# A change to a kernel

A Trainium2 kernel in raw Bass. Each change is traced through the code before it is run; then its result is given, and at the end why.

## The inputs

From the reference program:

~~~python
D_MODEL = 1024
BATCH = 1
SEQ = 1024
DEPTH = 2
DEC_BATCH = 1
DEC_SEQ = 64
PAST_LEN = 256
CHUNK = 64
N_MIXERS = 2
N_LRU_LAYERS = (DEPTH + 1) // 2
N_RWKV_LAYERS = DEPTH // 2
LRU_WIDTH = D_MODEL
LRU_BLOCKS = 8
LRU_BLOCK_DIM = LRU_WIDTH // LRU_BLOCKS
LRU_CONV = 4
LRU_C = 8.0
RWKV_HEAD = 64
RWKV_HEADS = D_MODEL // RWKV_HEAD
DECAY_LORA = 64
AAA_LORA = 64
GATE_LORA = 128
D_FF = 3 * D_MODEL
FFN_CONV = 3
RMS_EPS = 1e-6
GN_EPS = 64e-5
kernel_name = 'hybrid_rglru_rwkv7_convffn_stream_step'
~~~

The reference program's inputs, by name, type and shape:

~~~text
x_prompt: float32 [1, 1024, 1024]
x_sample: float32 [1, 64, 1024]
state_lru_conv: float32 [1, 1, 3, 1024]
state_lru_h: float32 [1, 1, 1024]
state_rwkv_shift: float32 [1, 1, 1024]
state_rwkv_wkv: float32 [1, 1, 16, 64, 64]
state_ffn_conv: float32 [2, 1, 2, 6144]
norm_mix: float32 [2, 1024]
norm_ffn: float32 [2, 1024]
norm_final: float32 [1024]
lru_w_x: float32 [1, 1024, 1024]
lru_b_x: float32 [1, 1024]
lru_w_y: float32 [1, 1024, 1024]
lru_b_y: float32 [1, 1024]
lru_conv_w: float32 [1, 4, 1024]
lru_conv_b: float32 [1, 1024]
lru_ga_w: float32 [1, 8, 128, 128]
lru_ga_b: float32 [1, 8, 128]
lru_gx_w: float32 [1, 8, 128, 128]
lru_gx_b: float32 [1, 8, 128]
lru_lambda: float32 [1, 1024]
lru_w_out: float32 [1, 1024, 1024]
lru_b_out: float32 [1, 1024]
rw_mu: float32 [1, 6, 1024]
rw_w_r: float32 [1, 1024, 1024]
rw_w_k: float32 [1, 1024, 1024]
rw_w_v: float32 [1, 1024, 1024]
rw_w_o: float32 [1, 1024, 1024]
rw_w0: float32 [1, 1024]
rw_w1: float32 [1, 1024, 64]
rw_w2: float32 [1, 64, 1024]
rw_a0: float32 [1, 1024]
rw_a1: float32 [1, 1024, 64]
rw_a2: float32 [1, 64, 1024]
rw_g1: float32 [1, 1024, 128]
rw_g2: float32 [1, 128, 1024]
rw_k_k: float32 [1, 1024]
rw_k_a: float32 [1, 1024]
rw_r_k: float32 [1, 16, 64]
rw_ln_w: float32 [1, 1024]
rw_ln_b: float32 [1, 1024]
ffn_w_up: float32 [2, 1024, 6144]
ffn_conv_w: float32 [2, 3, 6144]
ffn_conv_b: float32 [2, 6144]
ffn_w_down: float32 [2, 3072, 1024]
~~~

## The kernel

This version passes the check below. Parts that the changes do not touch are left out, as marked.

~~~python
from contextlib import ExitStack
import numpy as np
import concourse.bass as bass
from concourse import mybir
ALU = mybir.AluOpType
ACT = mybir.ActivationFunctionType
F32 = mybir.dt.float32
F32R = mybir.dt.float32r
P = 128
D = 1024
KT = D // P
SEQ, DEC = 1024, 64
# ... lines 13 to 20 left out
CHUNK = 64
NCH = (SEQ + DEC) // CHUNK
PACK = NCH * CHUNK
SUMW = PACK // 4
HEADS = 2
# ... lines 26 to 28 left out
BATCHES = [(0, 6), (6, 12), (12, 17)]
NB = len(BATCHES)
JOBS = KT * NB
BW = 6 * CHUNK
# ... lines 33 to 48 left out
C_ONES, C_BD, C_MG = 0, 128, 256
C_LV = 384
# ... lines 51 to 58 left out
    def at(self, name, n):
        unit = 16 if name.startswith("dma_") else 1
        n += name in PRIMED
        assert n > 0, name
        per = self.per.get(name, 0) if self.turn is not None else 0
        return self.sems[name], self.turn * (unit * per) + unit * n if per else unit * n
    def next(self, name, k=1):
        self.n[name] = self.n.get(name, 0) + k
        return self.at(name, self.n[name])
    def own(self):
        return self.at(self.latest, self.n[self.latest])
    def made(self, name, n=None):
        self.n[name] = self.n.get(name, 0) + 1 if n is None else n
        self.latest = name
        return self.sems[name], 16 if name.startswith("dma_") else 1
# ... lines 74 to 93 left out
M_PROJ = M_N2 + 1
M_OUT = M_PROJ + 2 + 6 * KT
# ... lines 96 to 99 left out
def lows(name, rows):
    both = (rows - ALONE) // 2
    return both + ALONE if name == "h_lo1" else both
# ... lines 103 to 111 left out
def build(nc, io):
    ctx = ExitStack()
    with ctx:
        base = -(-nc.sbuf_base // 64) * 64
        def at(name, shape, offset, dt=F32):
            return nc.alloc_sbuf_tensor_at(name, [P] + shape, dt, offset=base + offset)
# ... lines 118 to 138 left out
        CO = at("CO", [C_LV], o); o += C_LV * 4
# ... lines 140 to 149 left out
        assert o + base <= nc.sbuf_usable_end, (o + base, nc.sbuf_usable_end)
        o = h_at
        AR = at("AR", [NCH, 2, CHUNK], o); o += NCH * 512
        G = at("G", [NCH, HEADS, 3 * CHUNK], o); o += NCH * 1536
        MT = at("MT", [NCH, CHUNK], o); o += PACK * 4
        UV = at("UV", [NCH, HEADS, CHUNK], o); o += NCH * 512
        RA = at("RA", [NCH, 2, CHUNK], o); o += NCH * 512
        W = at("W", [6, CHUNK], o); o += BW * 4
        RT = at("RT", [6, CHUNK], o); o += BW * 4
        PT = at("PT", [6, CHUNK], o); o += BW * 4
        M = at("M", [6, CHUNK], o); o += BW * 4
        B = at("B", [6, CHUNK], o); o += BW * 4
        NN = at("NN", [2, 6, CHUNK], o); o += 2 * BW * 4
        NI = at("NI", [6, CHUNK], o); o += BW * 4
        assert o <= p_at
# ... lines 165 to 170 left out
        assert o <= t_at
# ... lines 172 to 178 left out
        X2 = at("X2", [PACK], o); o += PACK * 4
        X3 = at("X3", [PACK], o); o += PACK * 4
        assert o <= w_at
# ... lines 182 to 185 left out
        SCAN = at("SCAN", [BW], o); o += BW * 4
# ... lines 187 to 190 left out
        assert o <= c_at, (o, c_at)
        PS = ctx.enter_context(nc.psum_tensor("PS", [P, 8, 512], F32))
        ACC = [PS[:, 0:3, 0:CW], PS[:, 3:6, 0:CW]]
        PAIR = PS[:, 3:5, :].rearrange("p b c -> p (b c)")
        def sum_parts(m):
            spare = 3 * (m % 2) + 2
            return [(PS[:, spare, CW:CW + COLS - 1024], 1024, COLS), (PS[:, 6, :], 0, 512), (PS[:, 7, :], 512, 1024)]
        names = """raw_in dma_w0 dma_w1 dma_vec dma_const dma_x0 dma_x1 dma_x2 dma_x3 dma_x4 dma_x5 dma_x6 dma_x7 dma_gw0 dma_gw1 dma_fp0 dma_fp1 dma_fs0 dma_fs1
            dma_spill0 dma_spill1 dma_spill2 dma_lr0 dma_lr1 dma_lr2 dma_lr3 dma_lr4 dma_in0 dma_in1 dma_in2 dma_pq0 dma_pq1 dma_pq2 dma_pair dma_sin dma_const2 dma_state
            dma_m0 dma_m1 dma_m2 dma_load0 dma_load1 dma_load2 dma_load3
            dma_y0 dma_y1 dma_st
# ... lines 202 to 208 stand in the diff
        sems = {n: ctx.enter_context(nc.semaphore(n)) for n in names}
        def vec(name, k):
            c = VAT[name] + k
            return V[:, c:c + 1]
        ONES, MG = CO[:, 0:P], CO[:, C_MG:C_MG + P]
        HALF = [slice(0, CHUNK), slice(CHUNK, P)]
# ... lines 215 to 244 left out
        def _(sp):
# ... lines 246 to 257 left out
            sp.dma_start(CO[:, :], io["consts"][:, 0:C_LV]).then_inc(*t.made("dma_const"))
# ... lines 259 to 313 left out
            for name in ("h_lo", "h_lo1"):
                sp.wait_ge(*t.at(name, lows(name, 6 * KT)))
            sp.wait_ge(*t.at("dma_spill0", 6))
            for b in range(NB):
                for tile, j in ((KK, 4), (LW, 0), (AA, 1), (RR, 3)):
                    load(b, 0, tile, j, f"dma_in{b}")
            sp.wait_ge(*t.at("acc_ready", M_OUT - 1))
# ... lines 321 to 327 left out
            sp.wait_ge(*t.at("acc_ready", M_OUT))
            weight(W_OUT)
            weight(W_OUT + 1)
            for b, count in enumerate(SPILLS):
                sp.wait_ge(*t.at(f"dma_spill{b}", count))
            def result(k):
# ... lines 334 to 339 stand in the diff
                    sp.wait_ge(*t.at("k_g", 8 * (job + 2)))
                    sp.wait_ge(*t.at("k_bonus", job + 2))
                    for tile, j in ((LW, 0), (KK, 4), (AA, 1), (RR, 3), (VV, 5)):
                        load(b, f, tile, j, f"dma_in{b}")
                if 0 <= job < JOBS:
                    f, b = divmod(job, NB)
# ... lines 346 to 348 left out
                    if b == NB - 1:
                        sp.dma_start(SIN[:, :], io["wkv"][f]).then_inc(*t.made("dma_sin"))
                if job == JOBS - 1:
                    sp.wait_ge(*t.at("m_clear", 1))
                    for b in range(NB):
                        sp.wait_ge(*t.at(f"dma_m{b}", KT - 1))
                    for k in range(4):
                        result(k)
# ... lines 357 to 362 stand in the diff
                        sp.wait_ge(*t.next("k_s", NCH))
                        for q in range(2):
                            dst = io["wkv_out"][q][f]
                            sp.dma_start(dst, SE[q][:, :]).then_inc(*t.made("dma_state"))
            for job in range(-1, JOBS - 2):
# ... lines 368 to 379 stand in the diff
            ffn(1, W_FFN2, KT + 2 * FT)
            for cols in (WIDE, LAST):
                for k in range(KT):
                    sp.wait_ge(*t.next("y_dve"))
# ... lines 384 to 388 left out
        def _(act):
# ... lines 390 to 394 left out
            def w_hi(n, ready):
# ... lines 396 to 400 left out
                run(WH[n % 2][:, :, :], RAW[n % 2][:, :, :], ACT.Copy, "w_hi")
# ... lines 402 to 405 left out
            def norm(m, source, n=None, weights=None):
# ... lines 407 to 415 left out
                run(DV[:, 13, 0:1], CO[:, 0:1], ACT.Ln, "primed")
# ... lines 417 to 422 left out
            def scaled_hi(k, name):
                run(HH[:, k, :], X[:, k, :], ACT.Copy, "h_hi", scale=vec(name, k))
            def inverse_root(m, out):
# ... lines 426 to 430 left out
                run(out[:, 0:1024], PS[:, 6:8, :].rearrange("p b c -> p (b c)"), ACT.Ln, "root_ln", bias=RMS_EPS, scale=1.0 / D, own=False)
                run(out, out, ACT.Exp, "rstd", scale=-0.5)
            def h_hi(k, source="h_full", row=None):
                if source:
                    act.wait_ge(*t.next(source))
                run(HH[:, k, :], T[:, 4 + k % 4 if row is None else row, 0:COLS], ACT.Copy, "h_hi")
# ... lines 437 to 441 left out
            def p_hi(slot, src):
                act.wait_ge(*t.next("p_full"))
                run(PH[:, slot, :], src, ACT.Copy, "p_hi")
# ... lines 445 to 467 left out
            for k in range(KT):
                if k == 3:
                    evacuate(m, row3(T[:, 0, PAD:ROW]), ACT.Copy)
# ... lines 471 to 475 left out
            run(DV[:, 13, 0:1], CO[:, 0:1], ACT.Ln, "primed")
            evacuate(m + 1, row3(LS[0]), ACT.Copy)
# ... lines 478 to 561 left out
            assert (m, n) == (M_N2, W_PROJ)
            plus = added(m - KT)
            def added_and_shift(k):
                if k in (1, 3):
                    act.wait_ge(*t.next("mu_w"))
                    run(TR[:, 6 + k // 2, 0:D], T[:, k // 2, 0:D], ACT.Copy, "sh_hi")
# ... lines 568 to 572 left out
            def mix_half():
                nonlocal halves
                if halves < len(MIXES) * KT:
                    j, k = MIXES[halves // KT], halves % KT
                    name = "h_lo1" if k % 2 else "h_lo"
                    before = lows(name, 3 * KT + halves - k)
# ... lines 579 to 581 left out
                    elif k == 0:
                        for name in ("h_lo", "h_lo1"):
                            act.wait_ge(*t.at(name, lows(name, 3 * KT + halves)))
                    elif k >= 6:
                        act.wait_ge(*t.at(name, before + 1))
                    run(T[:, mix_row(halves), 0:COLS], HF[:, k, PAD:ROW], ACT.Copy, "mixhalf", scale=DV[:, j, k:k + 1])
                    halves += 1
            def mix_hi(m, k):
                nonlocal mixed
                if k < KT - 1:
                    act.wait_ge(*t.next("h_used"))
# ... lines 593 to 598 left out
            for k in range(KT):
                act.wait_ge(*t.at("hf", 2 * k + 3))
                run(HS[:, k, :], HF[:, k, PAD - 2:ROW], ACT.Copy, "h_hi")
# ... lines 602 to 608 left out
            half_acc = lambda h: ACC[m % 2][HALF[h]]
            run(row3(lora)[HALF[0]], half_acc(0), ACT.Tanh, "lora")
            run(row3(lora)[HALF[1]], half_acc(1), ACT.Copy, f"taken{m % 2}", n=m // 2 + 1)
            mix_hi(m + 1, KT - 1)
            evacuate(m + 1, row3(lora_g), ACT.Sigmoid)
            run(TR[:, 0, 0:COLS], lora, ACT.Copy, "lora_hi")
            w_hi(n + 1, m + 2)
            for name in ("h_lo", "h_lo1"):
                act.wait_ge(*t.at(name, lows(name, 3 * KT) + 3))
            run(TR[:, 2, 0:COLS], lora_g, ACT.Copy, "lora_hi")
            m, n = m + 2, n + 2
            spills = 2
            def spill(m, j, f, func, bias=0.0):
                nonlocal spills
                b = spills % 3
                row = SR[:, 0:COLS] if b == 2 else HF[:, 4, 0:COLS] if spills > 26 and b == 0 else T[:, 6 + b, 0:COLS]
                if spills >= 5:
                    act.wait_ge(*t.at(f"dma_spill{b}", (spills - 2) // 3))
                evacuate(m, row3(row), func, bias=bias)
                if t.latest:
                    act.wait_ge(*t.own())
                act.dma_start(scr[j, f], row).then_inc(*t.made(f"dma_spill{b}"))
                t.latest = f"taken{m % 2}"
                spills += 1
            spill(m, 3, 0, ACT.Copy)
# ... lines 634 to 656 left out
            for f in range(KT):
                spill(m, 2, f, ACT.Copy)
# ... lines 659 to 661 left out
            w_hi(n, m)
            n += 1
            for j in range(3, 6):
                for f in range(j == 3, KT):
# ... lines 666 to 677 stand in the diff
                    m += 1
# ... lines 679 to 685 stand in the diff
                    act.wait_ge(*t.next(f"dma_load{k % 4}", 2))
                    h_hi(k, None)
            def interval(job):
                has_s, has_l, has_n = 0 <= job < JOBS, 0 <= job + 1 < JOBS, job >= 1
                has_p, has_k = 0 <= job + 2 < JOBS, job + 3 < JOBS
                a, z = BATCHES[job % NB]
                la, lz = BATCHES[(job + 1) % NB]
                pb = (job + 2) % NB
                pa, pz = BATCHES[pb]
                lo, hi = pa * CHUNK, pz * CHUNK
                kf, kb = divmod(job + 3, NB)
                klo, khi = BATCHES[kb][0] * CHUNK, BATCHES[kb][1] * CHUNK
                pf, nf = (job + 2) // NB, (job - 1) // NB
                na, nz = BATCHES[(job - 1) % NB]
                q1 = Q1[:, na * CHUNK:nz * CHUNK]
                q, inv = job + 2, job + 1
                def bank(n, chunks_, half=slice(0, P)):
                    return PS[half, n, 0:chunks_ * CHUNK].rearrange("p (n c) -> p n c", c=CHUNK)
                def pair(n, s, half=slice(0, P)):
                    return PAIR[half, 0:n * P].rearrange("p (n s c) -> p n s c", s=2, c=CHUNK)[:, :, s, :]
                def turned(k):
                    if has_l:
                        act.wait_ge(*t.at("k_mb", MB_ALL * inv + (4 * k if k < LEVELS - 1 else MB_ALL)))
                        run(MT[:, la:lz, :], bank(5, lz - la), ACT.Copy, "k_mtc", own=False)
                def scaled_key():
                    if has_k and job > -3:
                        act.wait_ge(*t.next(f"dma_in{kb}", 10 if kb == NB - 1 else 5))
                        run(X1[:, klo:khi], KK[:, klo:khi], ACT.Copy, "k_kk", scale=PP[:, kf, 0:1], own=False)
                def key_square():
                    if has_k and job > -3:
                        act.wait_ge(*t.at("k_kk", job + 4))
                        run(X2[:, klo:khi], X1[:, klo:khi], ACT.Square, "k_sq", own=False)
                def turned_removal():
                    if has_l:
                        act.wait_ge(*t.at("k_nm", inv + 1))
                        run(RA[:, la:lz, 0, :], pair(lz - la, 1), ACT.Copy, "k_ra0", own=False)
                def spread_out():
                    if has_l:
                        act.wait_ge(*t.next("k_ra", 2))
                        run(RA[:, la:lz, 1, :], bank(7, lz - la), ACT.Copy, "k_rae", own=False)
                def norm_ln():
                    if has_k:
                        act.wait_ge(*t.next("k_max"))
                        run(X2[:, klo:khi], X2[:, klo:khi], ACT.Ln, "k_ln", scale=float(2 ** LNS), own=False)
                def norm_exp():
# ... lines 731 to 736 stand in the diff
                        for h in range(HEADS):
                            run(UV[HALF[h], a:z, h, :], pair(z - a, 1, HALF[h]), ACT.Copy, "k_sae", own=False)
                def solved_keys():
                    if has_s:
                        act.wait_ge(*t.at("k_w", 2 * job + 2))
                        run(W[:, 0:z - a, :], pair(z - a, 0), ACT.Copy, "k_we", own=False)
                def decay_in():
                    if has_p:
                        act.wait_ge(*t.next("k_scan"))
                        run(Z2[:, pa:pz, 1:], chunks(Z1[:, lo:hi]), ACT.Exp, "k_ez2", scale=-DECAY, own=False)
                def growth():
                    if has_p:
                        act.wait_ge(*t.at("k_ez2", job + 3))
                        run(Z1[:, lo:hi], Z1[:, lo:hi], ACT.Exp, "k_ez1", scale=DECAY, own=False)
                def key_factor():
                    if has_p:
                        run(X3[:, lo:hi], AA[:, lo:hi], ACT.Identity, "k_ka", scale=PP[:, pf, 1:2], bias=PP[:, pf, 3:4], own=False)
# ... lines 754 to 756 left out
                        run(q1, flat(Y)[:, na * CHUNK:nz * CHUNK], ACT.Square, "k_csq", own=False)
                def affine():
                    if has_n:
                        y = flat(Y)[:, na * CHUNK:nz * CHUNK]
# ... lines 761 to 766 stand in the diff
                            run(UV[HALF[1 - h], pa:pz, h, :], bank(3, pz - pa, HALF[1 - h]), ACT.Copy, "k_vt", own=False)
                def group_ln():
                    if has_n:
                        act.wait_ge(*t.next("s_var", 2))
                        run(q1, PS[:, 2, 0:(nz - na) * CHUNK], ACT.Ln, "k_gln", scale=1.0 / CHUNK, bias=GN_EPS, own=False)
# ... lines 772 to 775 left out
                def keys():
                    if has_p:
                        act.wait_ge(*t.next("k_tb", 2))
                        run(G[:, pa:pz, :, 2 * CHUNK:].rearrange("p n h c -> p h n c"),
                            PS[:, 3:5, 0:(pz - pa) * CHUNK].rearrange("p h (n c) -> p h n c", c=CHUNK), ACT.Copy, "k_bkt", own=False)
                def outputs_y():
                    if has_s:
# ... lines 783 to 785 left out
                        run(Y[:, a:z, :], bank(1, z - a), ACT.Copy, "k_ys", own=False)
# ... lines 787 to 789 left out
                if job == JOBS:
                    w_hi(W_OUT, M_OUT)
                centred_square()
                if job == JOBS:
# ... lines 794 to 805 left out
                if job == JOBS:
# ... lines 807 to 810 left out
                if job == JOBS:
# ... lines 812 to 817 left out
            for job in range(-3, JOBS + 1):
                interval(job)
            rows_in(4, 5)
            act.wait_ge(*t.at("k_out", JOBS))
            act.wait_ge(*t.at("dma_state", 2 * KT))
            w_hi(W_OUT + 1, M_OUT)
            rows_in(6, 7)
            m, n = M_OUT + KT, W_OUT + 2
            ready = added(m - KT)
            for k in range(KT):
# ... lines 828 to 832 left out
                if k == KT - 2:
                    for r in range(KT - 1):
                        act.wait_ge(*t.next("h_used"))
# ... lines 836 to 838 left out
            assert (m, n) == (M_N4, N_TILES)
# ... lines 840 to 851 left out
            run(DV[:, 13, 0:1], CO[:, 0:1], ACT.Ln, "primed")
# ... lines 853 to 856 left out
            final_root(PS[:, 6:8, 0:CW], row2(T[:, 2, WIDE]))
            for k in range(4, KT):
                final_square(m + k, k, LAST, sums)
            run(DV[:, 13, 0:1], CO[:, 0:1], ACT.Ln, "primed")
            final_root(PS[:, 0, 0:CW], T[:, 2, LAST])
        @block.gpsimd
        def _(pool):
# ... lines 864 to 916 left out
            assert n == W_PROJ
# ... lines 918 to 948 left out
            assert n == W_OUT
# ... lines 950 to 953 left out
            def interval(job):
                has_l, has_p, has_n = 0 <= job + 1 < JOBS, 0 <= job + 2 < JOBS, job >= 1
                la, lz = BATCHES[(job + 1) % NB]
                pa, pz = BATCHES[(job + 2) % NB]
                lo, hi = pa * CHUNK, pz * CHUNK
                na, nz = BATCHES[(job - 1) % NB]
                nlo, nhi = na * CHUNK, nz * CHUNK
                def near_left():
                    if has_p:
# ... lines 963 to 967 left out
                        for h in range(HEADS):
                            tt(NN[HALF[1 - h], 1, 0:n, :], G[HALF[h], pa:pz, h, 0:CHUNK],
                               LV[HALF[h], 1, :].unsqueeze(1).to_broadcast([CHUNK, n, CHUNK]), ALU.mult, "k_n1")
                def unit_plus():
                    if has_p:
                        n = pz - pa
                        pool.wait_ge(*t.at("k_n1", 2 * job + 6))
                        if has_l:
                            pool.wait_ge(*t.at("k_mb", MB_ALL * (job + 1) + 4))
                        tt(NI[:, 0:n, :], NN[:, 1, 0:n, :], IST[:, :].unsqueeze(1).to_broadcast([P, n, CHUNK]),
                           ALU.add, "k_nti", own=False)
# ... lines 979 to 984 stand in the diff
                        pool.wait_ge(*t.next("k_rn"))
                        tt(X1[:, lo:hi], X1[:, lo:hi], X2[:, lo:hi], ALU.mult, "k_kn", own=False)
                def taken_key():
                    if has_p:
                        pool.wait_ge(*t.at("k_kn", job + 3))
                        tt(X2[:, lo:hi], X1[:, lo:hi], AA[:, lo:hi], ALU.mult, "k_b", own=False)
                def grown_taken():
                    if has_p:
                        pool.wait_ge(*t.at("k_ez1", job + 3))
                        pool.wait_ge(*t.at("k_b", job + 3))
                        tt(BK[HALF[0], pa:pz, 0, :], chunks(X2[HALF[0], lo:hi]), chunks(Z1[HALF[0], lo:hi]), ALU.mult, "k_bk", own=False)
                def grown_key():
                    if has_p:
                        pool.wait_ge(*t.at("k_ez1", job + 3))
                        pool.wait_ge(*t.next("k_k2"))
                        tt(BK[:, pa:pz, 1, :], chunks(KK[:, lo:hi]), chunks(Z1[:, lo:hi]), ALU.mult, "k_bk1", own=False)
# ... lines 1001 to 1008 left out
                def gated():
                    if has_n:
                        b = (job - 1) % NB
                        pool.wait_ge(*t.next(f"dma_pq{b}", 2 if b == NB - 1 else 1))
# ... lines 1013 to 1019 left out
                if job == JOBS:
                    pool.wait_ge(*t.at("k_pp", JOBS))
# ... lines 1022 to 1027 left out
            for job in range(-3, JOBS + 1):
# ... lines 1029 to 1034 left out
        def _(pe):
            t = Tally(pe, sems)
            def split_product(m, blocks, last=None):
# ... lines 1038 to 1040 left out
                for i, (wh, wl, xh, xl, before, after) in enumerate(blocks):
                    if before:
                        before()
                    for q, (a, b) in enumerate(((wh, xh), (wh, xl), (wl, xh))):
                        for j in range(CH):
                            mm = pe.matmul(acc[:, j, :], a, b[:, j * CW:(j + 1) * CW],
                                           start=(i == 0 and q == 0), stop=(i == len(blocks) - 1 and q == 2))
# ... lines 1048 to 1060 stand in the diff
                    if d % 4 == 0:
                        pe.wait_ge(*t.next("w_lo"))
                    w = (n + d // 4) % 2
                    split_product(m + d, [(WH[w][:, 2 * (d % 4) + k, :], WL[w][:, 2 * (d % 4) + k, :],
# ... lines 1065 to 1077 left out
            def sums_of_squares(m, spare_next):
                pe.wait_ge(*t.next("summed", KT - 1))
                t.n["squared"] += KT
                for i, (out, a, z) in enumerate(sum_parts(m)):
                    mm = pe.matmul(out, ONES, T[:, 3, a:z], start=True, stop=True, skip_group_check=True)
# ... lines 1083 to 1101 left out
            up(m, n, fresh=True, alone=True)
            up(m + 1, n + 1)
            pe.wait_ge(*t.at("dma_const", 1))
            pe.wait_ge(*t.at("taken0", 1))
            t.n["squared"] = t.n["root_ln"] = 0
            sums_of_squares(m + 2, True)
            up(m + 2, n + 2)
            gates(m + 3, 0)
            up(m + 5, n + 3)
            gates(m + 6, 1)
            m, n = m + 8, n + 4
            for g in range(1, LRU_GROUPS):
                up(m, n)
                up(m + 1, n + 1)
                gates(m + 2, 2 * g)
                up(m + 4, n + 2)
                gates(m + 5, 2 * g + 1)
                up(m + 7, n + 3)
                m, n = down(m + 8, n + 4, g - 1)
            m, n = down(m, n, LRU_GROUPS - 1)
            def final_down(m, n):
                pe.wait_ge(*t.next("p_lo", 2))
                for a, z in ((0, 2), (2, 3)):
                    for d in range(KT):
# ... lines 1126 to 1137 left out
                        if a and d == 3:
                            pe.wait_ge(*t.next("summed", KT - 1))
                            for j in range(2):
                                mm = pe.matmul(PS[:, 6 + j, 0:CW], ONES, T[:, 3, j * CW:(j + 1) * CW], start=True, stop=True)
                            mm.then_inc(*t.made("normed"))
                pe.wait_ge(*t.next("summed", KT - 2))
                pe.matmul(PS[:, 0, 0:CW], ONES, T[:, 3, LAST], start=True, stop=False)
                pe.wait_ge(*t.next("squared", 2 * KT))
                pe.matmul(PS[:, 0, 0:CW], ONES, T[:, 5, LAST], start=False, stop=True).then_inc(*t.made("normed"))
            def ffn(m, n, final=False):
                def step(m, n, fresh=False):
                    for q in range(4):
                        up(m + q, n + q, fresh=fresh and q == 0, alone=True,
                           between=(lambda: sums_of_squares(m, False)) if fresh and q == 1 else None)
                    return m + 4, n + 4
                m, n = step(m, n, fresh=True)
# ... lines 1154 to 1168 left out
            for k, q in [(k, q) for k in range(KT - 2) for q in range(2)] + [(k, q) for q in range(2) for k in (KT - 2, KT - 1)]:
# ... lines 1170 to 1172 left out
                    for i, (w, x, c) in enumerate(((WH[s][:, k, :], HS, 2), (WL[s][:, k, :], HS, 2), (sh, HS, 1), (sl, HS, 1),
                                                   (WH[s][:, k, :], HSL, 2), (sh, HSL, 1))):
                        if q == 0 and i == 4:
                            pe.wait_ge(*t.next("h_lo1"))
# ... lines 1177 to 1181 left out
                    if q == 1 and k < KT - 1:
                        mm.then_inc(*t.made("h_used"))
            m, n = m + 2, n + 2
            up(m, n, fresh=True)
# ... lines 1186 to 1189 left out
            for f in range(KT):
                for q in range(2):
                    pe.wait_ge(*t.at(f"taken{(m + q) % 2}", (m + q) // 2))
                for i, (w, r) in enumerate(((WH[s], 0), (WH[s], 1), (WL[s], 0))):
                    for j in range(CH):
                        for q in range(2):
                            mm = pe.matmul(ACC[(m + q) % 2][:, j, :], w[HALF[q], f, :], TR[HALF[q], r, j * CW:(j + 1) * CW],
# ... lines 1197 to 1201 left out
            s = n % 2
            pe.wait_ge(*t.next("w_lo"))
            pe.wait_ge(*t.next("lora_lo"))
            for f in range(KT):
# ... lines 1206 to 1220 stand in the diff
                f, b = divmod(job, NB)
                a, z = BATCHES[b]
                la, lz = BATCHES[(job + 1) % NB]
                pb = (job + 2) % NB
                pa, pz = BATCHES[pb]
                ka, kz = BATCHES[(job + 3) % NB]
                na, nz = BATCHES[(job - 1) % NB]
# ... lines 1228 to 1234 left out
                def mul(out, lhsT, rhs, event=None, first=True):
                    mm = pe.matmul(out, lhsT, rhs, start=first, stop=True, skip_group_check=True)
                    if event:
                        mm.then_inc(*t.made(event))
                def tile(bank, h, i, w=CHUNK):
                    return PS[HALF[h], bank, i * w:(i + 1) * w]
                def sums(src, event, reader, count):
                    nonlocal bank2
                    if bank2:
                        pe.wait_ge(*t.at(*bank2))
                    bank2 = (reader, count)
                    for h in range(HEADS):
# ... lines 1247 to 1253 stand in the diff
                    if has_n:
                        held(("k_ys", job))
                        sums(flat(Y)[:, na * CHUNK:nz * CHUNK], "s_mean", "k_cent", job)
                def variances():
# ... lines 1258 to 1260 left out
                def bonus_sums():
                    if has_p:
                        held(("k_prep", q + 1))
                        sums(X3[:, pa * CHUNK:pz * CHUNK], "s_bon", "k_bonus", q + 1)
                def solved():
                    if not has_s:
                        return
                    held(("k_mtc", (LEVELS - 1) * (job + 1)), ("k_rae", job + 1), *([("k_ra0", inv + 1)] if has_l else []))
                    for i in range(a, z):
                        for h in range(HEADS):
                            mul(PAIR[HALF[h], (i - a) * P:(i - a + 1) * P], MT[HALF[1 - h], i, :],
                                RA[HALF[1 - h], i, :, :].rearrange("p s c -> p (s c)"), "k_w" if i == z - 1 else None)
                def moves_and_left(k):
# ... lines 1274 to 1277 left out
                    for i in range(6):
                        if has_s and a + i < z:
                            for h in range(HEADS):
                                mul(PAIR[HALF[h], i * P:(i + 1) * P], W[HALF[h], i, :], G[HALF[h], a + i, h, CHUNK:],
                                    "k_rp" if a + i == z - 1 else None)
                        if has_l and la + i < lz:
                            for h in range(HEADS):
                                mul(tile(6, 1 - h, i), G[HALF[h], la + i, h, 0:CHUNK], M[HALF[h], i, :],
                                    "k_lm" if la + i == lz - 1 else None)
                def fresh_state():
# ... lines 1288 to 1290 left out
                    for i in range(a, z):
                        for h in range(HEADS):
                            mul(tile(0, h, i - a), G[:, i, h, 2 * CHUNK:], UV[:, i, h, :], "k_q" if i == z - 1 else None, i == a)
                def fresh_out():
# ... lines 1295 to 1297 left out
                    for i in range(a, z):
                        for h in range(HEADS):
                            mul(tile(1, h, i - a), UV[:, i, h, :], G[:, i, h, CHUNK:2 * CHUNK], None, i == a)
                def link(i):
# ... lines 1302 to 1307 left out
                    for h in range(HEADS):
                        mul(tile(0, h, i), PT[HALF[h], i, :], S[HALF[h], :], "k_ch", False)
                    if i == 0:
                        held(("k_rt", job + 1))
                    for h in range(HEADS):
                        mul(tile(1, h, i), S[HALF[h], :], RT[HALF[h], i, :], "k_y" if c == z - 1 else None, False)
                def powers():
                    if not has_l:
                        return
                    held(("k_nm", inv + 1), ("k_n1", 2 * inv + 2), ("k_bm", lm * inv))
                    for i in range(la, lz):
                        for h in range(HEADS):
                            p = HALF[1 - h]
                            mul(tile(6, 1 - h, i - la), NN[p, 1, i - la, :], NN[p, 0, i - la, :], "k_nsq" if i == lz - 1 else None)
                def seed():
# ... lines 1323 to 1325 left out
                    for i in range(la, lz):
                        end = "k_mb" if i == lz - 1 else None
                        for h in range(HEADS):
                            p = HALF[1 - h]
                            mul(tile(7, h, i - la), NI[p, i - la, :], B[p, i - la, :], end, i == la)
                        for h in range(HEADS):
                            p = HALF[1 - h]
                            mul(tile(5, 1 - h, i - la), B[p, i - la, :], NI[p, i - la, :], end, i == la)
                def left_times(k):
# ... lines 1335 to 1337 left out
                    for i in range(la, lz):
                        for h in range(HEADS):
                            mul(tile(6, 1 - h, i - la), G[HALF[h], i, h, 0:CHUNK], M[HALF[h], i - la, :],
                                "k_lm" if i == lz - 1 else None)
                def grow(k):
# ... lines 1343 to 1345 left out
                    for i in range(la, lz):
                        end = "k_mb" if i == lz - 1 else None
                        if k < LEVELS - 1:
                            for h in range(HEADS):
                                mul(tile(7, h, i - la), MT[HALF[1 - h], i, :], B[HALF[1 - h], i - la, :], end, False)
                        for h in range(HEADS):
                            mul(tile(5, 1 - h, i - la), B[HALF[1 - h], i - la, :], MT[HALF[1 - h], i, :], end, False)
# ... lines 1353 to 1435 left out
        def _(dve):
# ... lines 1437 to 1696 left out
            def rest_of(k):
                dve.wait_ge(*t.at("h_hi", 2 * KT + k + 1))
                tt(HSL[:, k, :], HF[:, k, PAD - 2:ROW], HS[:, k, :], ALU.subtract, "h_lo1")
# ... lines 1700 to 1733 left out
            fill(Z2[:, :, 0:1], 1.0, "k_ones")
            dve.wait_ge(*t.at("dma_const2", 3))
            copy(BK[:, :, SLOTS - 1, :], IST[:, :].unsqueeze(1).to_broadcast([P, NCH, CHUNK]), "k_eye")
            def interval(job):
                has_s, has_l, has_n = 0 <= job < JOBS, 0 <= job + 1 < JOBS, job >= 1
                has_p, has_k = 0 <= job + 2 < JOBS, job + 3 < JOBS
                f, b = divmod(job, NB)
                a, z = BATCHES[b]
                la, lz = BATCHES[(job + 1) % NB]
                pb = (job + 2) % NB
                pa, pz = BATCHES[pb]
                lo, hi = pa * CHUNK, pz * CHUNK
                kf, kb = divmod(job + 3, NB)
                klo, khi = BATCHES[kb][0] * CHUNK, BATCHES[kb][1] * CHUNK
                pf = (job + 2) // NB
                na, nz = BATCHES[(job - 1) % NB]
                ncols = slice(na * CHUNK, nz * CHUNK)
                q, inv = job + 2, job + 1
                def bank(n, count):
                    return PS[:, n, 0:count * CHUNK].rearrange("p (n c) -> p n c", c=CHUNK)
# ... lines 1754 to 1773 left out
                def floor():
                    if has_k:
                        dve.wait_ge(*t.next("s_kk", 2))
                        ts(X2[:, klo:khi], PS[:, 2, 0:khi - klo], 1e-24, None, ALU.max, ALU.bypass, "k_max", own=False)
                def scan():
                    if has_p:
                        dve.wait_ge(*t.next(f"dma_in{pb}", 10 if pb == NB - 1 else 5))
                        dve.tensor_tensor_scan(Z1[:, lo:hi], SCAN[:, 0:hi - lo], LW[:, lo:hi], 0.0,
                                               ALU.mult, ALU.add).then_inc(*t.made("k_scan"))
                def key():
                    if has_p:
                        dve.wait_ge(*t.next("k_ka"))
                        tt(KK[:, lo:hi], X3[:, lo:hi], KK[:, lo:hi], ALU.mult, "k_k2", own=False)
                def removal():
# ... lines 1788 to 1793 stand in the diff
                        dve.wait_ge(*t.next("k_b"))
                        dve.wait_ge(*t.at("k_ez1", job + 3))
                        tt(BK[HALF[1], pa:pz, 2, :], chunks(X2[HALF[1], lo:hi]), chunks(Z1[HALF[1], lo:hi]), ALU.mult, "k_bkh", own=False)
                def weighted():
                    if has_p:
                        dve.wait_ge(*t.at("k_k2", job + 3))
                        stt(X3[:, lo:hi], RR[:, lo:hi], PP[:, pf, 2:3], KK[:, lo:hi], ALU.mult, ALU.mult, "k_prep", own=False)
                def bonus():
                    if has_p:
# ... lines 1803 to 1807 left out
                        tt(BON[:, lo:hi], PS[:, 2, 0:hi - lo], VV[:, lo:hi], ALU.mult, "k_bonus", own=False)
                def masked(g):
                    if has_p:
# ... lines 1811 to 1813 left out
                        tt(G[:, ga:gz, :, 0:P].rearrange("p n h c -> p h n c"),
                           PS[:, 3:5, 0:n * P].rearrange("p h (n c) -> p h n c", c=P),
                           MG.unsqueeze(1).unsqueeze(1).to_broadcast([P, HEADS, n, P]), ALU.mult, "k_gm", own=False)
# ... lines 1817 to 1824 left out
                def state(i):
# ... lines 1826 to 1835 left out
                    ts(out[:, :], PS[:, 0, i * CHUNK:(i + 1) * CHUNK], Z2[:, c, CHUNK:CHUNK + 1], None, ALU.mult, ALU.bypass, "k_s", own=False)
                def centred():
                    if has_n:
                        dve.wait_ge(*t.next("s_mean", 2))
                        stt(flat(Y)[:, ncols], PS[:, 2, 0:(nz - na) * CHUNK], -1.0 / CHUNK, flat(Y)[:, ncols],
# ... lines 1841 to 1869 left out
            for job in range(-3, JOBS - 1):
                interval(job)
            dve.wait_ge(*t.at("k_bk1", JOBS))
            fill(T[:, 4:8, SEQ:SAMPLE], 0.0, "m_clear")
            interval(JOBS - 1)
            interval(JOBS)
# ... lines 1876 to 1878 left out
            for b in range(NB):
                dve.wait_ge(*t.at(f"dma_m{b}", KT))
            m = M_OUT
# ... lines 1882 to 1909 left out
    upto, before = s[:, None] <= s[None, :], s[:, None] < s[None, :]
# ... lines 1911 to 1922 left out
def layout(a):
    f = lambda name: np.asarray(a[name])
    up, dn = f("ffn_w_up"), f("ffn_w_down")
# ... lines 1926 to 1991 left out
~~~

## The check

Each version is built for the chip and then run in the instruction-level simulator with its race detector on. The run must end, and the outputs must be finite and agree with the reference within bounds. A version can fail by a data race, a semaphore race, a deadlock, NaN or inf, wrong values, a read of memory that it has not written, or a refusal by the build. The simulator fills memory that was never written with NaN and refuses most reads of bytes that still belong to an earlier tile.

## Change 1, to the kernel above

~~~diff
--- before.py
+++ after.py
@@ -202,7 +202,7 @@
             w_hi w_lo acc_ready taken0 taken1 pads vprep absv hist kept tap conv gelu squared primed summed normed root_ln rstd y_dve
             h_full h_hi h_lo h_lo1 h_used mixhalf hf p_full p_hi p_lo tan root post
             lora lora_hi lora_lo lr_sig mu_w sh_hi sh_lo mu_part m_clear
-            k_kk k_sq s_kk k_max k_ln k_rn k_scan k_ones k_ez2 k_ez1 k_arr k_ar k_ka k_k2 k_prep k_kn k_bk1 k_b k_bk k_bkh k_eye k_n1 k_ra0
+            k_kk k_free k_sq s_kk k_max k_ln k_rn k_scan k_ones k_ez2 k_ez1 k_arr k_ar k_ka k_k2 k_prep k_kn k_bk1 k_b k_bk k_bkh k_eye k_n1 k_ra0
             s_bon k_bonus k_tv k_vt k_g k_gm k_tb k_bkt k_l0 k_nm k_nti k_nsq k_bx k_lm k_bm k_mb k_mc k_mtc k_om
             k_ra k_rae k_w k_we k_sae k_rp k_rt k_pp k_q k_ch k_s k_y k_ys
             s_mean k_cent k_csq s_var k_gln k_grs k_pn k_pt k_padd k_out""".split()
@@ -334,6 +334,8 @@
                 b = k % 4
                 sp.dma_start(T[:, 4 + b, 0:SEQ], scrm[k][:, 0:SEQ]).then_inc(*t.made(f"dma_load{b}"))
                 sp.dma_start(T[:, 4 + b, SAMPLE:COLS], scrm[k][:, SEQ:PACK]).then_inc(*t.made(f"dma_load{b}"))
+            def row_free(k):
+                sp.wait_ge(*t.at("h_lo1", lows("h_lo1", 6 * KT) + k - 3))
             def interval(job):
                 if job + 4 < JOBS:
                     f, b = divmod(job + 4, NB)
@@ -357,6 +359,10 @@
                 if job >= 1:
                     f, b = divmod(job - 1, NB)
                     a, z = BATCHES[b][0] * CHUNK, BATCHES[b][1] * CHUNK
+                    if job == JOBS:
+                        for k in range(4, KT - 1):
+                            row_free(k)
+                            result(k)
                     sp.wait_ge(*t.next("k_out"))
                     sp.dma_start(scrm[f][:, a:z], GG[:, a:z]).then_inc(*t.made(f"dma_m{b}"))
                     if b == NB - 1:
@@ -368,12 +374,10 @@
                 interval(job)
             for job in range(JOBS - 2, JOBS + 1):
                 interval(job)
-            for k in range(4, KT):
-                sp.wait_ge(*t.at("h_lo1", lows("h_lo1", 6 * KT) + k - 3))
-                if k == KT - 1:
-                    for b in range(NB):
-                        sp.wait_ge(*t.at(f"dma_m{b}", KT))
-                result(k)
+            row_free(KT - 1)
+            for b in range(NB):
+                sp.wait_ge(*t.at(f"dma_m{b}", KT))
+            result(KT - 1)
             for q in range(W_OUT + 2, W_FFN2 + 2):
                 weight(q)
             sp.dma_start(io["small"], ST[:, :, :]).then_inc(*t.made("dma_st"))
@@ -666,12 +670,14 @@
                     if f == KT - 1 and j < 5:
                         for k in range(KT):
                             mix_hi(m, k)
-                    if f == KT - 1 and j == 5:
+                    if f == KT - 2 and j == 5:
                         act.wait_ge(*t.at("k_om", 1))
                         act.wait_ge(*t.at("dma_spill0", 8))
-                        act.wait_ge(*t.next("dma_in0", 5))
+                        act.wait_ge(*t.next("dma_in0", 4))
                         run(X1[:, 0:BW], KK[:, 0:BW], ACT.Copy, "k_kk", scale=PP[:, 0, 0:1])
                         run(X2[:, 0:BW], X1[:, 0:BW], ACT.Square, "k_sq")
+                        t.n["dma_in0"] += 1
+                        break
                     spill(m, j, f, ACT.Copy)
                     if j < 5 and f - (j == 3) < 6:
                         mix_half()
@@ -679,7 +685,7 @@
                     if j < 5 or f < KT - 2:
                         w_hi(n, m)
                         n += 1
-            assert m == M_OUT
+            assert m == M_OUT - 2
             act.wait_ge(*t.at("dma_spill1", SPILLS[1]))
             def rows_in(*rows):
                 for k in rows:
@@ -731,6 +737,8 @@
                     if has_k:
                         act.wait_ge(*t.at("k_ln", job + 4))
                         run(X2[:, klo:khi], X2[:, klo:khi], ACT.Exp, "k_rn", scale=-0.5, bias=0.5 * LNS * float(np.log(2.0)), own=False)
+                    if job == -3:
+                        spill(M_OUT - 2, 5, KT - 2, ACT.Copy)
                 def solved_values():
                     if has_s:
                         act.wait_ge(*t.at("k_w", 2 * job + 2))
@@ -761,6 +769,8 @@
                         act.wait_ge(*t.next("k_pn"))
                         run(y, y, ACT.Identity, "k_pt", scale=PQ[:, nf, 0:1], bias=PQ[:, nf, 1:2], own=False)
                 def values():
+                    if job == -2:
+                        spill(M_OUT - 1, 5, KT - 1, ACT.Copy)
                     if has_p:
                         act.wait_ge(*t.next("k_tv", 2))
                         for h in range(HEADS):
@@ -979,6 +989,8 @@
                 def receptance():
                     if has_p:
                         pool.wait_ge(*t.next("k_ez2"))
+                        if job == -2:
+                            pool.wait_ge(*t.at("k_free", 1))
                         tt(AR[:, pa:pz, 1, :], chunks(RR[:, lo:hi]), Z2[:, pa:pz, 1:], ALU.mult, "k_arr", own=False)
                 def unit_key():
                     if has_p:
@@ -1048,13 +1060,13 @@
                     if after:
                         mm.then_inc(*t.made(after))
                 mm.then_inc(*t.made("acc_ready"))
-            def up(m, n, fresh=False, release=False, alone=False, between=None):
+            def up(m, n, fresh=False, release=False, alone=False, between=None, at=2, free=None):
                 s = n % 2
                 pe.wait_ge(*t.next("w_lo"))
                 split_product(m, [(WH[s][:, k, :], WL[s][:, k, :], HH[:, k, :], HL[:, k, :],
                                    (lambda k=k: pe.wait_ge(*t.next("h_lo1" if k % 2 or alone else "h_lo"))) if fresh else
-                                   between if k == 2 else None,
-                                   "h_used" if release and k < KT - 1 else None) for k in range(KT)])
+                                   between if k == at else None,
+                                   "k_free" if k == free else "h_used" if release and k < KT - 1 else None) for k in range(KT)])
             def down(m, n, s):
                 pe.wait_ge(*t.next("p_lo", 2))
                 for d in range(KT):
@@ -1206,15 +1218,24 @@
                 split_product(m, [(WH[s][:, f, :], WL[s][:, f, :], TR[:, 2, 0:COLS], TR[:, 3, 0:COLS], None, None)])
                 m += 1
             n += 1
+            def first_key_squares():
+                pe.wait_ge(*t.at("taken0", M_OUT // 2))
+                pe.wait_ge(*t.at("k_sq", 1))
+                for h in range(HEADS):
+                    pe.matmul(PS[HALF[h], 2, 0:BW], CO[HALF[h], C_BD + h * CHUNK:C_BD + (h + 1) * CHUNK], X2[HALF[h], 0:BW],
+                              start=True, stop=True, skip_group_check=True).then_inc(*t.made("s_kk"))
             for j in range(3):
                 for f in range(j == 0, KT):
-                    up(m, n, fresh=(f == 0), release=(j < 2 and f == KT - 1))
+                    if j == 2 and f == KT - 1:
+                        pe.wait_ge(*t.at("k_max", 1))
+                    up(m, n, fresh=(f == 0), release=(j < 2 and f == KT - 1),
+                       between=first_key_squares if j == 2 and f == KT - 2 else None, free=4 if j == 2 and f == KT - 1 else None)
                     m, n = m + 1, n + 1
             assert (m, n) == (M_OUT, W_OUT)
             pe.wait_ge(*t.at("dma_const2", 3))
             pe.wait_ge(*t.at("taken0", (M_OUT + 1) // 2))
             pe.wait_ge(*t.at("taken1", M_OUT // 2))
-            bank2 = None
+            bank2 = ("k_max", 1)
             def interval(job):
                 has_s, has_l, has_n = 0 <= job < JOBS, 0 <= job + 1 < JOBS, job >= 1
                 has_p, has_k = 0 <= job + 2 < JOBS, job + 3 < JOBS
@@ -1247,7 +1268,7 @@
                         mul(PS[HALF[h], 2, 0:src.shape[-1]], CO[HALF[h], C_BD + h * CHUNK:C_BD + (h + 1) * CHUNK],
                             src[HALF[h]], event)
                 def key_squares():
-                    if has_k:
+                    if has_k and job > -3:
                         held(("k_sq", job + 4))
                         sums(X2[:, ka * CHUNK:kz * CHUNK], "s_kk", "k_max", job + 4)
                 def means():
@@ -1788,6 +1809,8 @@
                     if has_p:
                         dve.wait_ge(*t.next("k_kn"))
                         dve.wait_ge(*t.next("k_ez2"))
+                        if job == -2:
+                            dve.wait_ge(*t.at("k_free", 1))
                         stt(AR[:, pa:pz, 0, :], chunks(X1[:, lo:hi]), -1.0, Z2[:, pa:pz, 0:CHUNK], ALU.mult, ALU.mult, "k_ar", own=False)
                 def grown_half():
                     if has_p:
~~~

### Trace

1. Hunks in order:
- names: adds semaphore `k_free`.
- SP: `row_free(k)` waits on `h_lo1`. `result(4..6)` moves into interval JOBS, ahead of its `k_out` store. `result(7)` stays after the `dma_m` waits.
- Act projection loop: at j=5, f=6 it waits `dma_in0` for 4, writes X1 and X2, adds 1 to its own count, and breaks. The assert becomes M_OUT-2.
- Act `norm_exp`, job -3: spills M_OUT-2. Act `values`, job -2: spills M_OUT-1.
- Pool `receptance` and DVE `removal` wait `k_free` 1 at job -2 before writing AR.
- PE `up`: gains `at` and `free`. `first_key_squares` writes bank 2 inside product M_OUT-2. The last `up` waits `k_max` 1 and marks `k_free` at k=4. `bank2` starts as ("k_max", 1). `key_squares` skips job -3.

2. Which accumulator holds M_OUT-2? `M_OUT = M_PROJ + 2 + 6*KT = M_N2 + 51`. The printed LRU groups (8 products each plus 8 per `down`) and the FFN steps of 4 come in even counts, so M_N2 is even and M_OUT is odd. M_OUT-2 is therefore odd and uses ACC[1], banks 3-5. M_OUT-3 and M_OUT-1 use ACC[0], banks 0-2.

3. Is bank 2 free for the early sums? `taken0` at M_OUT//2: the even products 0..M_OUT-3 number (M_OUT-1)/2 = M_OUT//2, so the wait covers the evacuation of M_OUT-3. Act issued that at f=5, before its break. The open group sits in banks 3-5, so a start in bank 2 clears none of its bits; the Trainium skill's PSUM page limits the zero region to one bank and the written quadrants.

4. Does DVE's read of bank 2 meet PE? DVE `floor` at job -3 waits `s_kk` 2, and both matmuls increment it. Until `pe.wait_ge(*t.at("k_max", 1))`, PE writes only banks 3-5. The last `up`, into banks 0-2, follows that wait. Act reads banks 3-5 for M_OUT-2 meanwhile, which are different banks.

5. Operands of the early sums: `C_BD` columns 128..255 lie in `CO[:, 0:C_LV]`, loaded under `dma_const`, which PE waited on near the start. X2[0:384] is ordered by `k_sq` 1. The instruction form equals `sums`; 384 columns fit a bank.

6. Does `dma_in0` at 4 mix increments? SP issues KK, LW, AA, RR for batch 0, then waits `acc_ready` M_OUT-1. That count is reached only after product M_OUT-2, which contains PE's `k_sq` 1 wait, which follows Act's `dma_in0` wait. The fifth load (VV, presumably in the left-out lines) thus cannot start before 64 has been seen. `t.n["dma_in0"] += 1` makes it 5, so the job 0 wait of +5 is 10, as before.

7. The wait `dma_spill1, SPILLS[1]` now stands ahead of two spills. Which queues are those? `spills` starts at 2. SP's `dma_spill0` 6 before loading KK (j=4, f=0) helps fix the numbering: (3,0) is 2, j=2 takes 3..10, j=3 takes 11..17, and (4,0) is 18, with 18%3=0 and sixth on queue 0. Then (5,0) is 26, (5,5) is 31, (5,6) is 32 and (5,7) is 33. The postponed ones use queues 32%3=2 and 33%3=0. The last on queue 1 is 31, already issued. Had 33 been on queue 1, Act would wait for its own later DMA.

8. X1 and X2 are written one spill earlier. Spill 32 only waited queue 2 at count 10, so no wait protecting X1/X2 was lost; `dma_spill0` 8 (index 24, last in T row 6) remains.

9. The postponed spills stage in SR and HF[:, 4]. Is either reused by interval tiles at job -2? Their offsets are left out. Before the change neither DVE nor Pool showed, in the printed lines, a wait for those two DMAs before the first tiles of job -2; this does not prove disjointness.

10. Circular wait at the end of the projections? Act: k_sq 1, then interval -3: `norm_ln` waits `k_max` 1 (DVE, from `s_kk`), exp, then spill M_OUT-2 on `acc_ready` M_OUT-1. PE reaches that after k_sq. PE's last `up` needs `k_max` 1, its weight (last `w_hi` call at f=5) and `taken0` of M_OUT-3. PE then waits `taken1` M_OUT//2 (M_OUT-2, Act at job -3) and `taken0` (M_OUT+1)//2 (M_OUT-1, Act in `values(-2)`). `values` spills before its `k_tv` wait, as needed. Act must meet no PE product of intervals -3/-2 before `values`; `norm_ln(-2)` waits `k_max` 2, which needs PE's interval. Act's call order is left out, so this stays a risk and not a finding. PE interval -3 itself is now empty of key squares.

11. What can now run beside the last `up`? At job -2: Z1, Z2, X1, X2, X3, KK, BK, AR. The overlay starting at `h_at` holds AR first, 17*512=8704 bytes, then G and the others. AR is over HH's first rows, presumably two of at least 1088 columns (8704 bytes). `k_free` fires on completion of block k=4, and the TensorE page says matmuls complete in program order, so rows 0..4 are read. Both AR writers wait for it. G is filled from `k_g`, UV from `k_tv`, both after PE enters its intervals. The other tiles are outside the h region; the last `up` reads only HH, HL and weights.

12. Can `k_free` block its own producer? Block 4 needs `k_max` 1 and the weight, both from before DVE's `removal(-2)`. Pool's wait is likewise downstream only. No cycle.

13. `bank2 = ("k_max", 1)`: the next `sums` waits for DVE's first read. DVE counts one `k_max` for job -3, so job -2's `held(("k_sq", job + 4))` is 2, matching Act's total of one early square plus one.

14. SP at job JOBS: `row_free(4)` waits `h_lo1` +1, k=6 waits +3. Rows 0..3 were loaded at JOBS-1. Act does `rows_in(4, 5)` after its loop, so rows 0..3 belong to the hidden parts of interval JOBS. If DVE makes the low parts of rows 0..2 there without needing the last `scrm` store, SP proceeds; DVE's `dma_m` KT wait comes after interval(JOBS). Data: scrm[4..6] need 7 stores per batch, waited at JOBS-1. The eighth on `dma_m0` may be in flight, but the same wait served results 0..3. GG's reuse would need the seventh store finished before the eighth is produced, though that line is hidden.

15. Weighing: no printed line gives a fault. The riskiest new access is the bank 2 write during an open projection, closed by `taken0` M_OUT//2 and `k_max` 1. The remaining risk is a deadlock through Act's hidden call order, or SP's earlier `row_free` waits. The counts match the queue and parity arithmetic throughout, so a pass is forecast.

Verdict before the run: it passes the check (chance of passing: 79 in 100).

### Result

The version passed the check.

## Why change 1 passed

A near version failed with a data race:

~~~text
RaceCondition: Single-core race (core 0)
WRITE(AR_79) without proper synchronization with prior op READ(HH_50) which is PE instruction #9141, but this WRITE is only synchronized with PE instructions through #9134.
Prior Instruction I-14738 :  PE Matmult out=[dt.float32@PS_set:[[4096, 128], [1, 364]]] in=[dt.float32r@HH_50_set:[[8736, 128], [1, 364]], dt.float32r@WL1_64_set:[[1024, 128], [1, 128]]] start_tensor_calc=False stop_tensor_calc=False tile_size=(128, 128) tile_position=(0, 0) 
[cut]
~~~

From that version to this one:

~~~diff
--- before.py
+++ after.py
@@ -203,5 +203,5 @@
             h_full h_hi h_lo h_lo1 h_used mixhalf hf p_full p_hi p_lo tan root post
             lora lora_hi lora_lo lr_sig mu_w sh_hi sh_lo mu_part m_clear
-            k_kk k_sq s_kk k_max k_ln k_rn k_scan k_ones k_ez2 k_ez1 k_arr k_ar k_ka k_k2 k_prep k_kn k_bk1 k_b k_bk k_bkh k_eye k_n1 k_ra0
+            k_kk k_free k_sq s_kk k_max k_ln k_rn k_scan k_ones k_ez2 k_ez1 k_arr k_ar k_ka k_k2 k_prep k_kn k_bk1 k_b k_bk k_bkh k_eye k_n1 k_ra0
             s_bon k_bonus k_tv k_vt k_g k_gm k_tb k_bkt k_l0 k_nm k_nti k_nsq k_bx k_lm k_bm k_mb k_mc k_mtc k_om
             k_ra k_rae k_w k_we k_sae k_rp k_rt k_pp k_q k_ch k_s k_y k_ys
@@ -990,4 +990,6 @@
                     if has_p:
                         pool.wait_ge(*t.next("k_ez2"))
+                        if job == -2:
+                            pool.wait_ge(*t.at("k_free", 1))
                         tt(AR[:, pa:pz, 1, :], chunks(RR[:, lo:hi]), Z2[:, pa:pz, 1:], ALU.mult, "k_arr", own=False)
                 def unit_key():
@@ -1059,5 +1061,5 @@
                         mm.then_inc(*t.made(after))
                 mm.then_inc(*t.made("acc_ready"))
-            def up(m, n, fresh=False, release=False, alone=False, between=None, at=2):
+            def up(m, n, fresh=False, release=False, alone=False, between=None, at=2, free=None):
                 s = n % 2
                 pe.wait_ge(*t.next("w_lo"))
@@ -1065,5 +1067,5 @@
                                    (lambda k=k: pe.wait_ge(*t.next("h_lo1" if k % 2 or alone else "h_lo"))) if fresh else
                                    between if k == at else None,
-                                   "h_used" if release and k < KT - 1 else None) for k in range(KT)])
+                                   "k_free" if k == free else "h_used" if release and k < KT - 1 else None) for k in range(KT)])
             def down(m, n, s):
                 pe.wait_ge(*t.next("p_lo", 2))
@@ -1228,5 +1230,5 @@
                         pe.wait_ge(*t.at("k_max", 1))
                     up(m, n, fresh=(f == 0), release=(j < 2 and f == KT - 1),
-                       between=first_key_squares if j == 2 and f == KT - 2 else None)
+                       between=first_key_squares if j == 2 and f == KT - 2 else None, free=4 if j == 2 and f == KT - 1 else None)
                     m, n = m + 1, n + 1
             assert (m, n) == (M_OUT, W_OUT)
@@ -1808,4 +1810,6 @@
                         dve.wait_ge(*t.next("k_kn"))
                         dve.wait_ge(*t.next("k_ez2"))
+                        if job == -2:
+                            dve.wait_ge(*t.at("k_free", 1))
                         stt(AR[:, pa:pz, 0, :], chunks(X1[:, lo:hi]), -1.0, Z2[:, pa:pz, 0:CHUNK], ALU.mult, ALU.mult, "k_ar", own=False)
                 def grown_half():
~~~

The easiest place to break is the overlay of AR on HH. Postponing the spill of product M_OUT-1 into `values` lets Act, Pool and DVE run the element work of job -2 while PE still reads HH in its last `up`. The two AR writers, `receptance` and `removal`, now wait `t.at("k_free", 1)`. PE raises it on the last matmul of block k=4, and the TensorE page says matmuls complete in program order, so rows 0 to 4 are read by then. The message gives HH 8736 elements per partition, 1092 per row. AR's first batch fills 6·2·64 = 768 elements, and all of AR is 17·2·64 = 2176, under two rows (2184).

The near version lacks exactly `k_free`, its increment and both waits. Its WRITE(AR_79) was ordered with PE only through #9134, while #9141 read HH. Likely #9134 is the end of product M_OUT-2, which Act awaited for its spill. Counting three matmuls each for WH·HH and WH·HL, #9141 is then the first WL·HH matmul of block 0, in row 0, the row AR begins over. The message names neither the writing engine nor the block. The deciding rule is the message's: a write needs an order after every earlier read of those bytes.

On a chip. No chip run of this version is shown, and a pass in the simulator leaves that open.

The trace in hindsight. The forecast was right. Step 11 decided it: AR is 17·512 = 8704 bytes, inside two HH rows (8736 bytes by the message), and `k_free` covers rows 0 to 4. Step 15 ranked the bank 2 write as riskiest; the near run failed at the AR write that step 11 closed. Steps 9, 10 and 14 rested on left-out offsets, Act's call order and DVE's interval JOBS; step 11's overlay was presumed, and the message confirms that AR meets HH. Step 7's numbering rested on a guess about the left-out spills. The pass settles the doubts about deadlock and staging rows for the simulator.

To carry over. When a postponed evacuation lets other engines start the next phase during the last product, list every tile overlaid on that product's operands, and check that each early writer is ordered after the last read of those rows, as here by a wait for an increment raised by a matmul at or after it.
